# A change to a kernel

A Trainium2 kernel in raw Bass. Each change is traced through the code before it is run; then its result is given, and at the end why.

## The inputs

From the reference program:

~~~python
D_MODEL = 1024
BATCH = 1
SEQ = 256
DEPTH = 1
DEC_BATCH = 1
DEC_SEQ = 512
PAST_LEN = 128
D_MIX = D_MODEL
MLA_HEADS = 8
MLA_NOPE = 64
MLA_ROPE = 32
MLA_V = 64
Q_RANK = 256
KV_RANK = 128
DIFF_HEADS = 4
DIFF_HEAD_DIM = 64
DIFF_ROT = DIFF_HEAD_DIM // 4
ROPE_THETA = 500000.0
Q_BLOCK = 128
N_GROUPS = 4
EXPERTS_PER_GROUP = 8
N_EXPERTS = N_GROUPS * EXPERTS_PER_GROUP
TOP_K_IN_GROUP = 2
EXPERT_FF = 256
EPS = 1e-6
D_DIFF_QK = DIFF_HEADS * 2 * DIFF_HEAD_DIM
D_DIFF_V = DIFF_HEADS * 2 * DIFF_HEAD_DIM
SPLIT_POINTS = (Q_RANK, Q_RANK + KV_RANK, Q_RANK + KV_RANK + MLA_ROPE,
                Q_RANK + KV_RANK + MLA_ROPE + D_DIFF_QK,
                Q_RANK + KV_RANK + MLA_ROPE + 2 * D_DIFF_QK)
D_IN = Q_RANK + KV_RANK + MLA_ROPE + 2 * D_DIFF_QK + D_DIFF_V
kernel_name = "hybrid_mla_diffattn_hmoe_encoder"
_drawn_inputs = setup_inputs
def setup_inputs(seed: int = 0) -> dict:
    key = jax.random.key(seed)
    ks = jax.random.split(key, 24)
    L = DEPTH
    def w(k, shape, fan_in):
        return jax.random.normal(k, shape, jnp.float32) * (fan_in ** -0.5)
    def gain(k, shape):
        return 1.0 + 0.02 * jax.random.normal(k, shape, jnp.float32)
    return {
        "x_prompt": jax.random.normal(ks[0], (BATCH, SEQ, D_MODEL), jnp.float32),
        "x_sample": jax.random.normal(ks[1], (DEC_BATCH, DEC_SEQ, D_MODEL), jnp.float32),
        "attn_norm": gain(ks[2], (L, D_MODEL)),
        "w_in": w(ks[3], (L, D_MODEL, D_IN), D_MODEL),
        "q_norm": gain(ks[4], (L, Q_RANK)),
        "w_uq": w(ks[5], (L, Q_RANK, MLA_HEADS * (MLA_NOPE + MLA_ROPE)), Q_RANK),
        "kv_norm": gain(ks[6], (L, KV_RANK)),
        "w_ukv": w(ks[7], (L, KV_RANK, MLA_HEADS * (MLA_NOPE + MLA_V)), KV_RANK),
        "diff_lq1": 0.1 * jax.random.normal(ks[8], (L, DIFF_HEAD_DIM), jnp.float32),
        "diff_lk1": 0.1 * jax.random.normal(ks[9], (L, DIFF_HEAD_DIM), jnp.float32),
        "diff_lq2": 0.1 * jax.random.normal(ks[10], (L, DIFF_HEAD_DIM), jnp.float32),
        "diff_lk2": 0.1 * jax.random.normal(ks[11], (L, DIFF_HEAD_DIM), jnp.float32),
        "diff_subln": gain(ks[12], (L, 2 * DIFF_HEAD_DIM)),
        "w_out": w(ks[13], (L, D_MIX, D_MODEL), D_MIX),
        "ffn_norm": gain(ks[14], (L, D_MODEL)),
        "router_group": w(ks[15], (L, D_MODEL, N_GROUPS), D_MODEL),
        "router_group_bias": 0.01 * jax.random.normal(ks[16], (L, N_GROUPS), jnp.float32),
        "router_expert": w(ks[17], (L, D_MODEL, N_EXPERTS), D_MODEL),
        "router_expert_bias": 0.01 * jax.random.normal(ks[18], (L, N_EXPERTS), jnp.float32),
        "w_gate": w(ks[19], (L, N_EXPERTS, D_MODEL, EXPERT_FF), D_MODEL),
        "w_up": w(ks[20], (L, N_EXPERTS, D_MODEL, EXPERT_FF), D_MODEL),
        "w_down": w(ks[21], (L, N_EXPERTS, EXPERT_FF, D_MODEL), EXPERT_FF),
        "final_norm": gain(ks[22], (D_MODEL,)),
    }
def setup_inputs(seed=0):
    import zlib
    import numpy as np
    out = dict(_drawn_inputs(seed))
    spreads = {}
    factors = {'q_norm': 4.303,
     'kv_norm': 5.174,
     'diff_lk1': 39.951,
     'diff_lq2': 38.404,
     'router_group_bias': 38.384,
     'router_expert_bias': 16.583,
     'final_norm': 7.959,
     'diff_subln': 8.0,
     'ffn_norm': 6.256}
    for name, (base, spread) in spreads.items():
        noise = np.random.default_rng([zlib.crc32(name.encode()), seed]).standard_normal(out[name].shape)
        drawn = base * np.exp(spread * noise) if base else spread * noise
        out[name] = __import__('jax').numpy.asarray(drawn.astype(out[name].dtype))
    for name, factor in factors.items():
        out[name] = (out[name] * factor).astype(out[name].dtype)
    return out
~~~

## The kernel

This version passes the check below. Parts that the changes do not touch are left out, as marked.

~~~python
import math
from contextlib import ExitStack
import numpy as np
import concourse.bass as bass
from concourse import mybir
P = 128
D = 1024
S_PROMPT, S_SAMPLE = 256, 512
T = S_PROMPT + S_SAMPLE
NT = T // P
DC = D // P
Q_RANK, KV_RANK, ROPE = 256, 128, 32
# ... lines 13 to 20 left out
NE = NG * EPG
# ... lines 22 to 27 left out
SLOTS = 64
NBLK = T // SLOTS
RING = 6
NGRP = -(-NE // RING)
YBUF = 3
# ... lines 33 to 36 left out
for _n, _w in (("ident", P), ("upper", P), ("cos_m", 4 * 16), ("sin_m", 4 * 16), ("cos_d", 4 * 8),
# ... lines 38 to 43 left out
def constants():
# ... lines 45 to 48 left out
    put("ident", np.eye(P))
    put("upper", np.triu(np.ones((P, P)), 1))
    for rot, cn, sn in ((ROPE, "cos_m", "sin_m"), (ROT, "cos_d", "sin_d")):
        half = rot // 2
        inv = np.float32(THETA) ** (-np.arange(half, dtype=np.float32) / np.float32(half))
        ang = np.arange(S_SAMPLE, dtype=np.float32)[:, None] * inv.astype(np.float32)[None, :]
        put(cn, np.cos(ang).reshape(4, P, half).transpose(1, 0, 2))
        put(sn, np.sin(ang).reshape(4, P, half).transpose(1, 0, 2))
# ... lines 57 to 59 left out
    put("steps", SLOTS * np.arange(1, NBLK))
    put("pack", 16.0 ** np.arange(RING))
    put("eps", EPS)
    put("iota_slot", np.arange(P) % SLOTS)
# ... lines 64 to 66 left out
    put("y_off", 4 * T + np.arange(P)[:, None] // SLOTS)
# ... lines 68 to 79 left out
N_UNITS = len(UNITS)
# ... lines 81 to 98 left out
def build(nc, A):
# ... lines 100 to 107 left out
    with ExitStack() as ctx:
# ... lines 109 to 112 left out
        psum = ctx.enter_context(nc.psum_tensor("banks", [P, 8, 512], f32))
        def bank(b):
            return psum[:, b, :]
# ... lines 116 to 118 left out
            def take(self, words):
                a = self.at
                self.at += words
                assert self.at <= self.end, (self.at, self.end)
                return arena[:, a:a + words]
# ... lines 124 to 145 left out
        def is_last(g, s):
            return isinstance(g, int) and g * RING + s == NE - 1
# ... lines 148 to 154 left out
        ident = const("ident")
# ... lines 156 to 165 left out
        rs = k.take(NT)
# ... lines 167 to 180 left out
        rope_t = m.take(4 * P)
        kpe_t = m.take(4 * 16 + ROPE)
        junk = m.take(512).bitcast(bf16)
        junk_l = m.take(192).bitcast(bf16)
        lam_in = m.take(4 * DD)
        lam_t = m.take(DD)
        lam_s = m.take(4)
        m = Area(M0, WORDS)
        p_tok = [m.take(1024).rearrange("p (a n) -> p a n", a=2) for _ in range(3)]
        pT = [m.take(1024).rearrange("p (a k n) -> p a k n", a=2, k=4) for _ in range(2)]
        od = [m.take(512).rearrange("p (q n) -> p q n", q=4) for _ in range(2)]
        mx = m.take(8).rearrange("p (u a) -> p u a", a=2)
        nbias = m.take(8).rearrange("p (u a) -> p u a", a=2)
        l_sum = m.take(12).rearrange("p (u a) -> p u a", a=2)
        rl = m.take(12).rearrange("p (u a) -> p u a", a=2)
        cmix = m.take(2)
        so = m.take(8)
        ro = m.take(8)
        junk_o = m.take(64).bitcast(bf16)
        m = Area(M0, WORDS)
# ... lines 201 to 207 stand in the diff
        m1_all = m.take(NT * NE).rearrange("p (t e) -> p t e", t=NT)
        m2_all = m.take(NT * NE).rearrange("p (t e) -> p t e", t=NT)
        macc = m.take(NT * NE).rearrange("p (t e) -> p t e", t=NT)
        r_g = m.take(3 * NG)
        r_e = m.take(4 * NE)
        slot_f = m.take(2)
        rank_f = m.take(2)
# ... lines 215 to 221 stand in the diff
        pk = m.take(NGRP * RING)
        logit = m.take(NT * (NG + NE)).rearrange("p (t e) -> p t e", t=NT)
        m = Area(WORDS - DC * (NG + NE) - DC, WORDS)
        w_r = m.take(DC * (NG + NE)).rearrange("p (c n) -> p c n", c=DC)
        gain_cols = m.take(DC)
        packed_i = k.take(2 * NGRP).bitcast(i32)
        ids_sb = const_sb[:, CONST["upper"][0]:CONST["rev_g"][0]].bitcast(u32)[:, 0:NBLK * NE]
        m = Area(M0, WORDS)
        x_pair = [m.take(D) for _ in range(RING // 2 + 1)]
        x_rows = [x_pair[i // 2][(i % 2) * SLOTS:(i % 2 + 1) * SLOTS, :] for i in range(RING + 1)]
        x_eT = [m.take(DC * SLOTS).rearrange("p (c n) -> p c n", c=DC) for _ in range(3)]
        silu_t = m.take(P)
        h_tok = m.take(P)
        h_T = m.take(P)
        m = Area(W0 + SLOT_W, QKV0)
        y_sb = [m.take(512) for _ in range(YBUF + 1)]
        m = Area(QKV0, R0)
        y_rows = m.take(2 * NT * D).rearrange("p (i d) -> p i d", i=2 * NT)
        gain_fin = m.take(D)
        junk_e = m.take(512).bitcast(bf16)
# ... lines 242 to 253 left out
        dve_chain = sem("dve_chain")
# ... lines 255 to 299 left out
        h2_stored = [sem(f"h2_stored{i}") for i in range(2)]
# ... lines 301 to 310 left out
        select_ready = sem("select_ready")
        chosen_psum = sem("chosen_psum")
        chosen_rows = sem("chosen_rows")
# ... lines 314 to 326 left out
        id_ready = sem("id_ready")
        rows_in = [sem(f"rows_in{i}") for i in range(RING + 1)]
        xeT_psum = sem("xeT_psum")
# ... lines 330 to 368 left out
        def members(g):
            return range(min(RING, NE - g * RING)) if isinstance(g, int) else range(RING)
        def rsqrt(engine, link, scratch, dst, src, n, scale):
            x, hx, t = (scratch[:, i * 8:i * 8 + n] for i in range(3))
            link(engine.tensor_scalar(x, src, scale, EPS, ALU.mult, ALU.add))
            link(engine.tensor_scalar(dst.bitcast(i32), x.bitcast(i32), -0.5, float(MAGIC), ALU.mult, ALU.add))
            link(engine.tensor_scalar(hx, x, -0.5, None, ALU.mult))
            for step in range(3):
                link(engine.tensor_tensor(t, dst, dst, ALU.mult))
                link(engine.tensor_tensor(t, t, hx, ALU.mult))
                if engine is nc.gpsimd:
                    link(engine.tensor_scalar(t, t, 1.5, None, ALU.add))
                    last = engine.tensor_tensor(dst, t, dst, ALU.mult)
                else:
                    last = engine.scalar_tensor_tensor(dst, t, 1.5, dst, ALU.add, ALU.mult)
# ... lines 384 to 387 left out
        def _(sp):
            sp.dma_start(gain_in, A["attn_norm"].rearrange("o (p c) -> (o p) c", c=DC)).then_inc(gain_loaded, 16)
            sp.dma_start(xgT[:, 0, :, :], A["xT"][:, 0, :, :]).then_inc(xT_in[0], 16)
            for i, what in enumerate((win_in[0], win0_rest_in)):
                c = slice(i * DC // 2, (i + 1) * DC // 2)
# ... lines 393 to 416 left out
            sp.dma_start(ids_dram.rearrange("(b r e) o -> r b (e o)", b=NBLK, e=NE),
                         yids_sb[0:SLOTS, :].rearrange("r (b e) -> r b e", b=NBLK)).then_inc(ids_zeroed, 16)
# ... lines 419 to 421 left out
            def load_expert(g, s):
# ... lines 423 to 425 left out
                later = not isinstance(g, int) or g > 0 and not last
                def paced(what, slot, back):
                    if later:
                        turn = g + (slot - back) // RING + 1
                        sp.wait_ge(what[(slot - back) % RING], 16 * turn)
                        sp.sem_inc(waited, 1)
                if later:
                    sp.wait_ge(last_done, e - RING + 1)
                    sp.sem_inc(waited, 1)
# ... lines 435 to 459 left out
            sp.wait_ge(chosen_psum, 1)
            load_expert(NGRP - 1, members(NGRP - 1)[-1])
            sp.wait_ge(ids_scattered, 2 * NT * 16)
            for h in range(2):
                sp.dma_start(yids_sb[h * SLOTS:(h + 1) * SLOTS, NE:].rearrange("r (b e) -> r b e", e=NE),
# ... lines 465 to 487 left out
            for h in range(2):
                sp.wait_ge(final_ready, NT + h)
                half = slice(h * 512, (h + 1) * 512)
                sp.dma_start(out[:, half], y_rows[:, 2 * NT - 2, half]).then_inc(out_stored, 16)
            sp.wait_ge(out_stored, (NT + 1) * 16)
        @block.gpsimd
        def _(pool):
            chain = [0]
            def link(ins):
                chain[0] += 1
                ins.then_inc(pool_chain, 1)
                pool.wait_ge(pool_chain, chain[0])
            def rotary(x1, x2, cos, sin, t, shape):
# ... lines 501 to 506 left out
                chain[0] += 4
                pool.wait_ge(pool_chain, chain[0])
                link(pool.tensor_tensor(x1, a[0], a[1], ALU.subtract))
                return pool.tensor_tensor(x2, a[2], a[3], ALU.add)
            def angle(name, t, half):
                tt = t if t < 2 else t - 2
                return const(name)[:, tt * half:(tt + 1) * half].unsqueeze(1)
# ... lines 514 to 578 left out
            for t in range(NT):
                pool.wait_ge(h2_ready, t + 1)
                pool.dma_start(h2_dram[t * P:(t + 1) * P, :], h2[t % 2]).then_inc(h2_stored[t % 2], 16)
# ... lines 582 to 585 left out
            pool.wait_ge(h2_stored[0], 3 * 16)
            pool.wait_ge(h2_stored[1], 3 * 16)
            def await_count(what, count):
                pool.wait_ge(what, count)
                pool.sem_inc(waited, 1)
            def gather(i, ids, column, ready, count):
                pool.tensor_copy(id_cur[0:SLOTS, i:i + 1], ids[0:SLOTS, bass.ds(column, 1)]).then_inc(ready, 1)
                await_count(ready, count)
                pool.indirect_dma_start(x_rows[i], None, h2_dram,
                                        bass.IndirectOffsetOnAxis(ap=id_cur[0:SLOTS, i:i + 1], axis=0),
                                        bounds_check=T - 1, oob_is_err=False).then_inc(rows_in[i], 16)
            def scatter(i, column, ready, count):
                pool.tensor_copy(yid_cur[:, i:i + 1], yids_sb[:, bass.ds(column, 1)]).then_inc(ready, 1)
                await_count(ready, count)
                pool.indirect_dma_start(y_dram, bass.IndirectOffsetOnAxis(ap=yid_cur[:, i:i + 1], axis=0), y_sb[i],
                                        None, bounds_check=4 * T - 1, oob_is_err=False).then_inc(y_stored[i], 16)
            def gather_main(g, s):
                e = g * RING + s
                if not isinstance(g, int) or e >= RING:
                    await_count(xeT_psum, e - RING + 1)
                gather(s % RING, ids_main, e, id_ready, e + 1)
            EX, YX = RING, YBUF
            AHEAD, BEHIND = 4, YBUF + 1
            def store_last(words, s, e):
                n, before = extras(words, s)
                await_count(y_out, e + before + n + 2)
                scatter(s % YBUF, n * NE + e, yid_ready, e + 1)
            def store_part(words, s, e):
                n, before = extras(words, s)
                with pool.If(n > 0):
                    await_count(y_out, e + before + n + 1)
                    part = nc.s_assert_within(n - 1, 0, NBLK - 2, skip_runtime_bounds_check_because="0 < n < NBLK")
                    scatter(YX, part * NE + e, e_yid, before + n)
            def rows_group(g):
                words = load_counts(pool, g)
                if not isinstance(g, int) or g:
                    words_before = load_counts(pool, g - 1)
                for s in members(g):
                    e = g * RING + s
                    if s >= BEHIND:
                        store_last(words, s - BEHIND, e - BEHIND)
                    elif not isinstance(g, int) or g:
                        store_last(words_before, s - BEHIND + RING, e - BEHIND)
                    n, before = extras(words, s)
                    with pool.If(n > 0):
                        await_count(e_xeT_psum, before + 1)
                        gather(EX, ids_sb, NE + e, e_id, before + 1)
                    if not isinstance(g, int) or e + AHEAD < NE:
                        gather_main(g, s + AHEAD)
                    if s:
                        store_part(words, s - 1, e - 1)
                    elif not isinstance(g, int) or g:
                        store_part(words_before, RING - 1, e - 1)
                    with pool.If(n > 1):
                        with pool.Fori(0, n - 1) as j:
                            c = before + j + 1
                            await_count(e_xeT_psum, c + 1)
                            more = nc.s_assert_within(j, 0, NBLK - 3, skip_runtime_bounds_check_because="j + 1 < n < NBLK")
                            gather(EX, ids_sb, (more + 2) * NE + e, e_id, c + 1)
# ... lines 645 to 654 stand in the diff
            rows_group(0)
            with pool.Fori(1, NGRP - 2) as g:
                rows_group(g)
            rows_group(NGRP - 2)
            words, words_before = rows_group(NGRP - 1)
            store_part(words, members(NGRP - 1)[-1], NE - 1)
            for e in range(NE - BEHIND, NE):
                s = e - (NGRP - 1) * RING
                store_last(*((words, s) if s >= 0 else (words_before, s + RING)), e)
            for i in range(YBUF):
                pool.wait_ge(y_stored[i], len(range(i, NE, YBUF)) * 16)
            pool.sem_inc(all_stored, 1)
        @block.scalar
        def _(act):
            chain = [0]
            def link(ins):
                chain[0] += 1
                ins.then_inc(act_chain, 1)
                act.wait_ge(act_chain, chain[0])
            def square(t):
# ... lines 675 to 678 left out
            def proj_evac(mm):
# ... lines 680 to 687 left out
                elif g < 3:
# ... lines 689 to 695 left out
                act.activation(dst, src, ACT.Copy, scale=rs[:, t:t + 1]).then_inc(proj_out, 1)
# ... lines 697 to 704 left out
            def cT_evac(t):
# ... lines 706 to 708 left out
                for j in range(3):
                    gain = gain_q[:, j:j + 1] if j < 2 else gain_kv
                    last = act.activation(cT[t % 2][:, j * P:(j + 1) * P], bank(2)[:, j * P:(j + 1) * P],
                                          ACT.Copy, scale=gain)
                last.then_inc(cT_ready, 1)
            def q_evac(t):
# ... lines 715 to 719 left out
                act.activation(q_tok, both, ACT.Copy, scale=rs_c[:, 2 * t:2 * t + 1]).then_inc(q_out, 1)
            def kT_evac(t):
                act.wait_ge(qkT_psum, t + 1)
                act.activation(kT[0:QK, :, t * P:(t + 1) * P],
                               psum[0:QK, 5:7, :].rearrange("p b (h n) -> p (b h) n", n=P),
                               ACT.Copy).then_inc(kT_ready, 1)
# ... lines 726 to 747 left out
            for i in range(N_UNITS + 4):
# ... lines 749 to 759 left out
                if 0 <= u < N_UNITS and is_mla(u):
# ... lines 761 to 763 left out
                    act.activation(pT[u % 2][:, 1, 0:nt, :],
                                   bank(4 + tau % 2)[:, 0:nt * P].rearrange("p (k n) -> p k n", n=P),
                                   ACT.Copy).then_inc(pT_act, 1)
                u = i - 1
                if 0 <= u < N_UNITS and is_mla(u):
                    act.wait_ge(rl_ready, u + 1)
                    p = p_tok[u % 3][:, 1, 0:UNITS[u][1] * P]
                    act.activation(p, p, ACT.Copy, scale=rl[:, u % 6, 1:2]).then_inc(p1_normed, 1)
                u = i - 3
                if 0 <= u < N_UNITS:
# ... lines 774 to 776 left out
                    if is_mla(u):
                        act.activation(aT[:, j, (seq0 + qt) * P:(seq0 + qt + 1) * P], o, ACT.Copy).then_inc(o_mla, 1)
                    else:
# ... lines 780 to 782 left out
                        act.activation(od[b % 2][:, qt, :], o, ACT.Copy, scale=rl[:, u % 6, 0:1]).then_inc(o_diff, 1)
# ... lines 784 to 790 left out
            def ffn_rms(t):
                half = ss_c[:, 2 * t:2 * t + 1]
                link(act.activation(half, half, ACT.Identity, bias=const("eps"), scale=1.0 / D))
                act.activation(rs[:, t:t + 1], ss_c[:, 2 * t + 1:2 * t + 2], ACT.Sqrt, bias=half,
                               scale=1.0 / D).then_inc(rms2_ready, 1)
            def x2T_evac(t):
                act.wait_ge(x2T_psum, 2 * t + 1)
                if t:
                    act.wait_ge(logits, t)
                act.activation(x2T[:, 0:DC // 2, :], bank(4).rearrange("p (c n) -> p c n", n=P), ACT.Copy).then_inc(x2T_act, 1)
            def ffn_norm(t):
                act.wait_ge(norm_ready, t + 1)
                if t >= 2:
                    act.wait_ge(h2_stored[t % 2], 16 * (t // 2))
                act.activation(h2[t % 2].rearrange("n (c p) -> n c p", c=DC), x_tok[:, t, :].rearrange("n (p c) -> n c p", c=DC),
                               ACT.Copy, scale=rs[:, t:t + 1]).then_inc(h2_ready, 1)
            act.wait_ge(odT_ready, 8)
            for t in range(NT):
                ffn_square(t, 0)
                if t == NT - 1:
                    x2T_evac(t)
                ffn_square(t, 1)
                ffn_rms(t)
# ... lines 814 to 823 stand in the diff
            def silu(k):
                act.wait_ge(gu_done, k + 1)
                act.activation(silu_t, bank(1)[:, 0:P], ACT.Silu).then_inc(silu_done, 1)
            def y_last(g, s):
                e = g * RING + s
                act.wait_ge(last_done, e + 1)
                if not isinstance(g, int) or e >= YBUF:
                    act.wait_ge(y_stored[s % YBUF], (g * (RING // YBUF) + s // YBUF) * 16)
                act.activation(y_sb[s % YBUF], bank(4), ACT.Copy).then_inc(y_out, 1)
            def y_part(c):
                with act.If(c > 0):
                    act.wait_ge(y_stored[YBUF], 16 * c)
                    act.sem_inc(waited, 1)
                act.wait_ge(part_done, c + 1)
                act.activation(y_sb[YBUF], bank(4), ACT.Copy).then_inc(y_out, 1)
            def act_group(g):
                words = load_counts(act, g)
                for s in members(g):
                    e = g * RING + s
                    n, before = extras(words, s)
                    silu(e + before)
                    if not isinstance(g, int) or e >= 1:
# ... lines 846 to 851 left out
            act.sem_inc(y_out, 1)
# ... lines 853 to 858 left out
            with act.If(before + n > 0):
                act.wait_ge(y_stored[YBUF], 16 * (before + n))
                act.sem_inc(waited, 1)
            act.sem_inc(all_stored, 1)
            act.activation(rs[:, NT - 1:NT], const("eps"), ACT.Sqrt, bias=const("eps"), scale=1.0).then_inc(act_chain, 1)
            chain[0] += 1
            act.wait_ge(act_chain, chain[0])
            for t in range(NT):
                act.wait_ge(y_added, t + 1)
                link(act.activation(junk_e, x_fin[:, t, :], ACT.Square, accum_out=ss[:, t:t + 1]))
                act.activation(rs[:, t:t + 1], ss[:, t:t + 1], ACT.Sqrt, bias=const("eps"), scale=1.0 / D).then_inc(rms_ready, 1)
        @block.vector
        def _(dve):
            chain = [0]
            def link(ins):
                chain[0] += 1
                ins.then_inc(dve_chain, 1)
                dve.wait_ge(dve_chain, chain[0])
# ... lines 877 to 894 left out
            def norm_x(t):
                dve.wait_ge(ss_ready, t + 1)
                rsqrt(dve, link, nw, rs[:, t:t + 1], ss[:, t:t + 1], 1, 1.0 / D).then_inc(rs_ready, 1)
# ... lines 898 to 903 left out
            for i in range(25):
                if i == 8:
# ... lines 906 to 910 left out
                    dve.sem_inc(lam_ready, 1)
# ... lines 912 to 942 left out
            for i in range(N_UNITS + O_LAG + 1):
                if i < N_UNITS:
                    u = i
                    nt = UNITS[u][1]
                    for a in range(2):
# ... lines 948 to 950 left out
                        dve.reduce_max(mx[:, u % 4, a:a + 1], bank(2 * (u % 2) + a)[:, 0:nt * P], X_).then_inc(dve_chain, 1)
                        chain[0] += 1
                    dve.wait_ge(dve_chain, chain[0])
# ... lines 954 to 956 left out
                if 0 <= u < N_UNITS:
# ... lines 958 to 966 left out
                    else:
                        link(dve.scalar_tensor_tensor(cmix[:, 0:1], l_sum[:, u % 6, 0:1], neglam, rl[:, u % 6, 1:2], ALU.mult, ALU.mult))
                        p = p_tok[u % 3]
                        dve.scalar_tensor_tensor(p[:, 0, 0:nt * P], p[:, 1, 0:nt * P], cmix[:, 0:1], p[:, 0, 0:nt * P],
                                                 ALU.mult, ALU.add).then_inc(p_mixed, 1)
# ... lines 972 to 993 left out
            gain_eT = gain_rows.unsqueeze(2).to_broadcast([P, DC, SLOTS])
            def residual(t, h):
                dve.wait_ge(oproj, 2 * t + h + 1)
                x = x_tok[:, t, h * 512:(h + 1) * 512]
                dve.tensor_tensor(x, x, bank(2 * (t % 2) + h), ALU.add).then_inc(x2_ready, 1)
# ... lines 999 to 1003 left out
            def norm(t):
                dve.wait_ge(rms2_ready, t + 1)
                dve.reciprocal(rs[:, t:t + 1], rs[:, t:t + 1]).then_inc(norm_ready, 1)
# ... lines 1007 to 1010 left out
            def route(t):
# ... lines 1012 to 1014 left out
                link(dve.scalar_tensor_tensor(logit[:, t, :], bank(logit_bank(t))[:, 0:NG + NE], rs[:, t:t + 1], bias_r,
                                              ALU.mult, ALU.add))
# ... lines 1017 to 1023 left out
                link(dve.tensor_tensor(masked.rearrange("p (g e) -> p g e", g=NG), el.rearrange("p (g e) -> p g e", g=NG),
                                       far.unsqueeze(2).to_broadcast([P, NG, EPG]), ALU.add))
# ... lines 1026 to 1029 left out
                link(dve.scalar_tensor_tensor(second, m1_all[:, t, :], -3e38, masked, ALU.mult, ALU.add))
# ... lines 1031 to 1034 left out
            def total(t):
                if t == 0:
                    dve.tensor_tensor(macc[:, t, :], m1_all[:, t, :], m2_all[:, t, :], ALU.add).then_inc(masks, 1)
                else:
                    link(dve.tensor_tensor(macc[:, t, :], macc[:, t - 1, :], m1_all[:, t, :], ALU.add))
                    dve.tensor_tensor(macc[:, t, :], macc[:, t, :], m2_all[:, t, :], ALU.add).then_inc(masks, 1)
                dve.wait_ge(masks, 3 * t + 3)
            def place(t):
                if t:
                    dve.wait_ge(id_psum, t)
                for i, mask in enumerate((m1_all, m2_all)):
                    dve.tensor_scalar(slot_of[:, i, 0, :], mask[:, t, :], const("pair_off")[:, 2 * t + i:2 * t + i + 1], None, ALU.mult)
                    dve.tensor_scalar(slot_of[:, i, 1, :], mask[:, t, :], const("tok_off")[:, t:t + 1], None, ALU.mult)
                dve.wait_ge(ranks, t + 1)
                rank = bank(6)[:, P:P + NE]
                for i, mask in enumerate((m1_all, m2_all)):
                    dve.tensor_tensor_reduce(r_e[:, i * NE:(i + 1) * NE], rank, mask[:, t, :], 1.0, 0.0, ALU.mult, ALU.add,
                                             rank_f[:, i:i + 1]).then_inc(dve_chain, 1)
                    chain[0] += 1
                dve.wait_ge(dve_chain, chain[0])
                for i in range(2):
                    dve.tensor_scalar(onehot[:, i, :], const("iota_slot"), rank_f[:, i:i + 1], None,
# ... lines 1057 to 1073 stand in the diff
                                             ALU.add, slot_f[:, i:i + 1]).then_inc(dve_chain, 1)
                    chain[0] += 1
                dve.wait_ge(dve_chain, chain[0])
                dve.scalar_tensor_tensor(slot_u[:, 2 * t:2 * t + 2], rank_f, float(NE), slot_f, ALU.mult,
                                         ALU.add).then_inc(slots_ready, 1)
                dve.wait_ge(slots_ready, t + 1)
            residual(0, 0)
            residual(0, 1)
            for t in range(NT):
                x2T_evac(t)
                norm(t)
                route(t)
                if t < NT - 1:
                    total(t)
                    residual(t + 1, 0)
                place(t)
                choose(t)
                if t < NT - 1:
                    slots(t)
                    residual(t + 1, 1)
            dve.wait_ge(id_psum, NT)
# ... lines 1095 to 1104 stand in the diff
            dve.wait_ge(counts_psum, 1)
            link(dve.tensor_copy(cnt[0:1, :], bank(2)[0:1, 0:NE]))
            link(dve.memset(extra[0:1, :], 0.0))
            ov = over[0:1, :].rearrange("o (e k) -> o e k", e=NE)
            link(dve.tensor_tensor(ov, cnt[0:1, :].unsqueeze(2).to_broadcast([1, NE, NBLK - 1]),
                                   const("steps")[0:1, :].unsqueeze(1).to_broadcast([1, NE, NBLK - 1]), ALU.is_gt))
            link(dve.reduce_sum(extra[0:1, 0:NE], ov, X_))
            by_group = extra[0:1, :].rearrange("o (g s) -> o g s", s=RING)
            pk3 = pk[0:1, :].rearrange("o (g s) -> o g s", s=RING)
            link(dve.tensor_tensor(pk3, by_group, const("pack")[0:1, :].unsqueeze(1).to_broadcast([1, NGRP, RING]), ALU.mult))
            link(dve.reduce_sum(r_e[0:1, 0:NGRP], pk3, X_))
            link(dve.reduce_sum(r_e[0:1, 16:16 + NGRP], by_group, X_))
            bg = over[0:1, 0:NGRP * NGRP].rearrange("o (g h) -> o g h", g=NGRP)
            link(dve.tensor_tensor(bg, const("before_g")[0:1, :].rearrange("o (g h) -> o g h", g=NGRP),
                                   r_e[0:1, 16:16 + NGRP].unsqueeze(1).to_broadcast([1, NGRP, NGRP]), ALU.mult))
            link(dve.reduce_sum(r_e[0:1, NGRP:2 * NGRP], bg, X_))
            link(dve.tensor_copy(packed_i[0:1, :], r_e[0:1, 0:2 * NGRP]))
            dve.sem_inc(counts_ready, 1)
            def ids_further():
                rest = slice(NE, NBLK * NE)
                dve.wait_ge(ids_loaded, 32)
                dve.tensor_scalar(ids_sb[0:SLOTS, rest], yids_sb[0:SLOTS, rest], 1, None, ALU.logical_shift_right).then_inc(dve_chain, 1)
                chain[0] += 1
                dve.wait_ge(dve_chain, chain[0])
                dve.tensor_scalar(yids_sb[:, rest], yids_sb[:, rest], 2.0, const("map_rows")[:, 1:2], ALU.mult,
                                  ALU.add).then_inc(ids_ready, 1)
# ... lines 1131 to 1134 left out
            def gate_values():
# ... lines 1136 to 1139 left out
                link(dve.scalar_tensor_tensor(nw[:, 0:NT], second, 1.0, nw[:, 0:NT], ALU.add, ALU.mult))
# ... lines 1141 to 1151 left out
            def dve_group(g):
                words = load_counts(dve, g)
                for s in members(g):
# ... lines 1155 to 1158 left out
                    if isinstance(g, int) and e == 0:
                        ids_further()
                    if not isinstance(g, int) or e + 1 < NE:
                        dve.wait_ge(xeT_psum, e + 2)
# ... lines 1163 to 1174 left out
            def combine(t):
                dve.wait_ge(yrows_in[t], 16)
                x = x_fin[:, t, :]
                link(dve.scalar_tensor_tensor(x, y_rows[:, 2 * t, :], gates[:, 2 * t:2 * t + 1], x, ALU.mult, ALU.add))
                if t == 0:
                    dve.wait_ge(y1_in, 16)
                dve.scalar_tensor_tensor(x, y_rows[:, 2 * t + 1, :], gates[:, 2 * t + 1:2 * t + 2], x, ALU.mult,
                                         ALU.add).then_inc(y_added, 1)
            def final(t):
                dve.wait_ge(rms_ready, t + 1)
                link(dve.reciprocal(rs[:, t:t + 1], rs[:, t:t + 1]))
                for half in ([slice(0, D)] if t < NT - 1 else [slice(0, 512), slice(512, D)]):
                    dve.scalar_tensor_tensor(y_rows[:, 2 * t, half], x_fin[:, t, half], rs[:, t:t + 1], gain_fin[:, half],
# ... lines 1188 to 1196 left out
        def _(pe):
            def proj(mm, half):
                g, t = divmod(mm, 6)
                if half == 0:
# ... lines 1201 to 1204 left out
                elif mm == 0:
                    pe.wait_ge(win0_rest_in, 16)
                w = group_w(g)
                for c in range(4 * half, 4 * half + 4):
                    last = nc.tensor.matmul(bank(mm % 2)[:, 0:GROUP_COLS[g]], xgT[:, t, c, :], w[:, c, :],
                                            start=(c == 0), stop=(c == DC - 1))
                if half == 1:
                    last.then_inc(proj_done, 1)
            def latent_transpose(t):
# ... lines 1214 to 1218 left out
                for j in range(3):
                    last = nc.tensor.transpose(bank(2)[:, j * P:(j + 1) * P], c_tok[t % 3][:, j * P:(j + 1) * P], ident)
# ... lines 1221 to 1235 left out
            def head_transpose(t):
# ... lines 1237 to 1239 left out
                for b, src in ((3, q_tok), (5, k_tok)):
                    for h in range(HEADS):
                        last = nc.tensor.transpose(bank(b + h // 4)[0:QK, (h % 4) * P:(h % 4 + 1) * P],
                                                   src[:, h * QK:(h + 1) * QK], ident)
                last.then_inc(qkT_psum, 1)
            def diff_transpose(mm):
# ... lines 1246 to 1249 left out
                for h in range(DH):
                    last = nc.tensor.transpose(bank(7)[:, h * P:(h + 1) * P], qk_tok[mm % 2][:, h * P:(h + 1) * P], ident)
# ... lines 1252 to 1265 left out
            def score(u):
                seq0, nt, kind, j, qt = UNITS[u]
                tok = slice((seq0 + qt) * P, (seq0 + qt + 1) * P)
                keys = slice(seq0 * P, (seq0 + nt) * P)
# ... lines 1270 to 1275 left out
                else:
                    for k in range(nt // 2):
                        cols = slice(k * 2 * P, (k + 1) * 2 * P)
                        here = slice((seq0 + 2 * k) * P, (seq0 + 2 * k + 2) * P)
                        for a in range(2):
                            rows = slice(a * DD, (a + 1) * DD)
# ... lines 1282 to 1285 left out
            def wait_bank_read(tau):
                if tau >= 2:
# ... lines 1288 to 1290 left out
                    elif a:
# ... lines 1292 to 1294 left out
            def transpose_p(u):
# ... lines 1296 to 1301 left out
                for a in range(2 if is_mla(u) else 1):
                    tau = TURN[("p", u, a)]
                    wait_bank_read(tau)
                    for kt in range(nt):
                        last = nc.tensor.transpose(bank(4 + tau % 2)[:, kt * P:(kt + 1) * P],
                                                   p_tok[u % 3][:, a, kt * P:(kt + 1) * P], ident)
# ... lines 1308 to 1329 left out
            def transpose_o(u):
# ... lines 1331 to 1334 left out
                for qt in range(nt):
                    last = nc.tensor.transpose(bank(4 + tau % 2)[:, qt * P:(qt + 1) * P], od[b % 2][:, qt, :], ident)
# ... lines 1337 to 1358 left out
            for i in range(N_UNITS + O_LAG + 1):
# ... lines 1360 to 1368 left out
                if i in (N_UNITS + 1, N_UNITS + 3):
                    half = (i - N_UNITS) // 2
                    out_part(0, range(half * DC, (half + 1) * DC))
            def x2_transpose(t, h):
# ... lines 1373 to 1375 left out
                for c in range(DC // 2):
                    at = (h * DC // 2 + c) * P
                    last = nc.tensor.transpose(bank(4 + h)[:, c * P:(c + 1) * P], x_tok[:, t, at:at + P], ident)
# ... lines 1379 to 1387 left out
                    last = nc.tensor.matmul(bank(logit_bank(t))[:, 0:NG + NE], x2T[:, c, :], w_r[:, c, :],
                                            start=(c == 0), stop=(c == DC - 1))
                if h == 1:
                    last.then_inc(logits, 1)
            def rank(t):
                out = bank(6)[:, P:P + NE]
                if t < NT - 1:
                    pe.wait_ge(masks, 3 * t + 1)
                if t:
                    pe.wait_ge(onehot_ready, 2 * t)
                    pe.wait_ge(masks, 3 * t)
                    nc.tensor.matmul(out, ones, macc[:, t - 1, :], start=True, stop=False)
                pe.wait_ge(masks, 3 * t + 1)
                nc.tensor.matmul(out, const("upper"), m1_all[:, t, :], start=(t == 0), stop=False)
                pe.wait_ge(masks, 3 * t + 2)
                nc.tensor.matmul(out, const("upper"), m2_all[:, t, :], start=False, stop=True).then_inc(ranks, 1)
            def place(t):
                table = bank(7)[:, 0:2 * NE]
                pe.wait_ge(onehot_ready, 2 * t + 2)
                for i in range(2):
                    last = nc.tensor.matmul(table, onehot[:, i, :], slot_of[:, i, :, :].rearrange("p w e -> p (w e)"),
# ... lines 1409 to 1417 stand in the diff
            for t in range(1, NT):
                out_part(t, range(0, 3))
                if t >= 2:
                    place(t - 2)
                x2_transpose(t - 1, 0)
                x2_transpose(t - 1, 1)
                out_part(t, range(3, 6))
                router(t - 1, 0)
                router(t - 1, 1)
                out_part(t, range(6, 13))
                rank(t - 1)
                out_part(t, range(13, 16))
            x2_transpose(NT - 1, 0)
            place(NT - 2)
# ... lines 1432 to 1440 stand in the diff
            nc.tensor.matmul(counts, ones, m2_all[:, NT - 1, :], start=False, stop=True).then_inc(counts_psum, 1)
            place(NT - 1)
            choose(NT - 1).then_inc(chosen_psum, 1)
            def rows_transpose(b, i, chunks):
                for c in chunks:
                    half = slice((i % 2) * SLOTS, (i % 2 + 1) * SLOTS)
                    last = nc.tensor.transpose(bank(b)[:, c * SLOTS:(c + 1) * SLOTS],
                                               x_rows[i][:, c * P:(c + 1) * P], ident[half, half])
                return last
            def gate_up(b, i, w):
                w = w[:, 0:4096].rearrange("p (g c n) -> p g c n", g=2, c=DC)
                for c in range(DC):
                    for h in range(2):
                        last = nc.tensor.matmul(bank(b)[h * SLOTS:(h + 1) * SLOTS, 0:2 * P].rearrange("p (g n) -> p g n", g=2),
                                                x_eT[i][:, c, :], w[:, :, c, h * P:(h + 1) * P],
                                                start=(c == 0), stop=(c == DC - 1))
                return last
            def down(w, h):
                w = w[:, 4096:6144].rearrange("p (j n) -> p j n", j=2)
                for j in range(2):
                    last = nc.tensor.matmul(bank(4)[h * SLOTS:(h + 1) * SLOTS, :], h_T[:, j * SLOTS:(j + 1) * SLOTS],
                                            w[:, j, h * 512:(h + 1) * 512], start=(j == 0), stop=(j == 1))
                return last
            def await_count(what, count):
# ... lines 1465 to 1471 stand in the diff
                rows_transpose(6, RING, range(DC)).then_inc(e_xeT_psum, 1)
            def down_before(k, g, s, done):
                pe.wait_ge(hT_ready, k)
                pe.wait_ge(y_out, k)
                down(weights(g, s % RING), 0)
                down(weights(g, s % RING), 1).then_inc(done, 1)
            def h_transpose(k):
                pe.wait_ge(h_ready, k + 1)
                nc.tensor.transpose(bank(3)[:, 0:P], h_tok, ident).then_inc(hT_psum, 1)
            def down_weights(g, s):
                if not is_last(g, s):
                    await_count(down_loaded[s % RING], 16 * (g + s // RING + 1))
            def pe_group(g):
                first = isinstance(g, int) and g == 0
                if not first:
                    words = load_counts(pe, g)
                for s in members(g):
                    e = g * RING + s
                    if is_last(g, s):
                        pe.wait_ge(last_loaded, 48)
                    else:
                        pe.wait_ge(gate_loaded[s], 16 * (g + 1))
# ... lines 1494 to 1505 stand in the diff
                        down_weights(g, s - 1)
                        down_before(k, g, s - 1, last_done)
                    h_transpose(k)
                    with pe.If(n > 0):
                        down_weights(g, s)
                        with pe.Fori(0, n) as j:
                            transpose_further(before + j)
                            pe.wait_ge(hT_ready, k + j + 1)
                            pe.wait_ge(y_out, k + j + 1)
                            down(weights(g, s), 0)
                            pe.wait_ge(e_xeT, before + j + 1)
                            gate_up(1, 2, weights(g, s)).then_inc(gu_done, 1)
                            down(weights(g, s), 1).then_inc(part_done, 1)
                            h_transpose(k + j + 1)
# ... lines 1520 to 1526 stand in the diff
            words = pe_group(NGRP - 1)
            s = members(NGRP - 1)[-1]
            n, before = extras(words, s)
            down_before(NE + before + n, NGRP - 1, s, last_done)
WEIGHTS = ["attn_norm", "w_in", "w_uq", "w_ukv", "diff_lq1", "diff_lk1", "diff_lq2",
           "diff_lk2", "w_out", "ffn_norm", "w_gate", "w_up", "w_down", "final_norm"]
def kernel(**inputs):
    import concourse.bacc as _bacc
    from concourse.bass_utils import run_bass_kernel_spmd as _run
    nc = _bacc.Bacc("TRN2", target_bir_lowering=False, num_devices=1)
    x = np.concatenate([np.asarray(inputs["x_prompt"])[0], np.asarray(inputs["x_sample"])[0]], axis=0)
    arrays = {
        "x": np.ascontiguousarray(x),
        "xT": np.ascontiguousarray(x.reshape(NT, P, P, DC).transpose(2, 0, 3, 1)),
        "consts": constants(),
        "pairid": np.ascontiguousarray(np.arange(2 * T, dtype=np.uint32).reshape(NT, P, 2).transpose(1, 0, 2).reshape(P, 2 * NT)),
    }
    arrays["gains"] = np.ascontiguousarray(np.concatenate(
        [np.asarray(inputs[n]).reshape(-1, P) for n in ("q_norm", "kv_norm", "diff_subln")], axis=0).T)
    router = np.concatenate([np.asarray(inputs[n])[0] for n in ("router_group", "router_expert")], axis=1)
# ... lines 1547 to 1559 left out
~~~

## The check

Each version is built for the chip and then run in the instruction-level simulator with its race detector on. The run must end, and the outputs must be finite and agree with the reference within bounds. A version can fail by a data race, a semaphore race, a deadlock, NaN or inf, wrong values, a read of memory that it has not written, or a refusal by the build. The simulator fills memory that was never written with NaN and refuses most reads of bytes that still belong to an earlier tile.

## Change 1, to the kernel above

~~~diff
--- before.py
+++ after.py
@@ -201,7 +201,8 @@
         x2T = m.take(D).rearrange("p (c n) -> p c n", c=DC)
         h2 = [m.take(D) for _ in range(2)]
         onehot = m.take(2 * P).rearrange("p (i n) -> p i n", i=2)
-        select = m.take(NT * 2 * SLOTS).rearrange("p (t e n) -> p t e n", t=NT, e=2)
+        select = m.take(NT * SLOTS).rearrange("p (t n) -> p t n", t=NT)
+        x_sel = m.take(512)
         junk_c = m.take(256).bitcast(bf16)
         slot_of = m.take(4 * NE).rearrange("p (i w e) -> p i w e", i=2, w=2)
         ones = m.take(P)
@@ -215,7 +216,7 @@
         bias_r = m.take(NG + NE)
         top = m.take(1)
         max_g, max_1, max_2 = (m.take(NT) for _ in range(3))
-        share = m.take(4).rearrange("p (i e) -> p i e", i=2)
+        share = m.take(2)
         cnt = m.take(NE)
         over = m.take(NE * (NBLK - 1))
         extra = m.take(NGRP * RING)
@@ -645,10 +646,10 @@
                             await_count(y_out, e + c + 1)
                             scatter(YX, more * NE + e, e_yid, c)
                 return words, words_before if not isinstance(g, int) or g else None
-            pool.sem_inc(id_ready, 2)
-            gather_main(0, 2)
+            pool.sem_inc(id_ready, 1)
+            gather_main(0, 1)
             note_pairs(NT - 1)
-            for s in range(3, AHEAD):
+            for s in range(2, AHEAD):
                 gather_main(0, s)
             pool.wait_ge(counts_ready, 1)
             pool.wait_ge(ids_ready, 3)
@@ -814,10 +815,8 @@
                 if t < NT - 1:
                     x2T_evac(t)
                 ffn_norm(t)
-            act.wait_ge(h2_stored[0], (NT // 2) * 16)
             act.wait_ge(chosen_psum, 1)
-            act.activation(x_pair[0].rearrange("n (c p) -> n c p", c=DC)[:, :, 0:SLOTS], bank(4).rearrange("n (p c) -> n c p", c=DC),
-                           ACT.Copy).then_inc(chosen_rows, 1)
+            act.activation(x_sel[:, 0:256], bank(4)[:, 0:256], ACT.Copy).then_inc(chosen_rows, 1)
             act.wait_ge(gates_in, 1)
             act.activation(gate_in, gate_in, ACT.Exp).then_inc(gates_exp, 1)
             act.wait_ge(counts_ready, 1)
@@ -1057,17 +1056,13 @@
                                       ALU.is_equal).then_inc(onehot_ready, 1)
             def choose(t):
                 for i, mask in enumerate((m1_all, m2_all)):
-                    dve.tensor_scalar(share[:, i, :], mask[:, t, 0:2], rs[:, t:t + 1], None, ALU.mult).then_inc(dve_chain, 1)
+                    dve.tensor_scalar(share[:, i:i + 1], mask[:, t, 0:1], rs[:, t:t + 1], None, ALU.mult).then_inc(dve_chain, 1)
                     chain[0] += 1
                 dve.wait_ge(dve_chain, chain[0])
                 dve.wait_ge(onehot_ready, 2 * t + 2)
-                for e in range(2):
-                    dve.tensor_scalar(select[:, t, e, :], onehot[:, 0, 0:SLOTS], share[:, 0, e:e + 1], None, ALU.mult).then_inc(dve_chain, 1)
-                    chain[0] += 1
-                dve.wait_ge(dve_chain, chain[0])
-                for e in range(2):
-                    dve.scalar_tensor_tensor(select[:, t, e, :], onehot[:, 1, 0:SLOTS], share[:, 1, e:e + 1], select[:, t, e, :],
-                                             ALU.mult, ALU.add).then_inc(select_ready, 1)
+                link(dve.tensor_scalar(select[:, t, :], onehot[:, 0, 0:SLOTS], share[:, 0:1], None, ALU.mult))
+                dve.scalar_tensor_tensor(select[:, t, :], onehot[:, 1, 0:SLOTS], share[:, 1:2], select[:, t, :],
+                                         ALU.mult, ALU.add).then_inc(select_ready, 1)
             def slots(t):
                 for i, mask in enumerate((m1_all, m2_all)):
                     dve.tensor_tensor_reduce(r_e[:, i * NE:(i + 1) * NE], const("iota_e"), mask[:, t, :], 1.0, 0.0, ALU.mult,
@@ -1095,10 +1090,8 @@
             table = bank(7)[:, 0:2 * NE]
             dve.tensor_scalar(ids_main, table[:, NE:2 * NE], float(T), None, ALU.add).then_inc(ids_ready, 1)
             dve.tensor_scalar(yids_sb[:, 0:NE], table[:, 0:NE], 2.0, const("y_off"), ALU.mult, ALU.add).then_inc(ids_ready, 1)
-            dve.wait_ge(h2_stored[0], (NT // 2) * 16)
             dve.wait_ge(chosen_psum, 1)
-            dve.tensor_copy(x_pair[0].rearrange("n (c p) -> n c p", c=DC)[:, :, SLOTS:P],
-                            bank(5).rearrange("n (p c) -> n c p", c=DC)).then_inc(chosen_rows, 1)
+            dve.tensor_copy(x_sel[:, 256:512], bank(4)[:, 256:512]).then_inc(chosen_rows, 1)
             slots(NT - 1)
             dve.wait_ge(xeT_psum, 1)
             dve.tensor_tensor(x_eT[0], bank(0).rearrange("p (c n) -> p c n", c=DC), gain_eT, ALU.mult).then_inc(xeT_ready, 1)
@@ -1409,9 +1402,9 @@
                                             start=(t == 0 and i == 0), stop=(t == NT - 1 and i == 1))
                 last.then_inc(id_psum, 1)
             def choose(t):
-                pe.wait_ge(select_ready, 2 * t + 2)
+                pe.wait_ge(select_ready, t + 1)
                 for h in range(2):
-                    last = nc.tensor.matmul(bank(4 + h), select[:, t, :, :].rearrange("p e n -> p (e n)"),
+                    last = nc.tensor.matmul(bank(4)[h * SLOTS:(h + 1) * SLOTS, :], select[:, t, :],
                                             x_tok[:, t, h * 512:(h + 1) * 512], start=(t == 0), stop=(t == NT - 1))
                 return last
             pe.wait_ge(ones_ready, 1)
@@ -1432,9 +1425,11 @@
             x2_transpose(NT - 1, 1)
             router(NT - 1, 0)
             router(NT - 1, 1)
-            for t in range(NT - 1):
+            for t in range(3):
                 choose(t)
             rank(NT - 1)
+            choose(3)
+            choose(4)
             counts = bank(2)[:, 0:NE]
             nc.tensor.matmul(counts, ones, macc[:, NT - 2, :], start=True, stop=False)
             nc.tensor.matmul(counts, ones, m1_all[:, NT - 1, :], start=False, stop=False)
@@ -1465,7 +1460,7 @@
                 pe.wait_ge(what, count)
                 pe.sem_inc(waited, 1)
             def transpose_rows(g, s):
-                await_count(rows_in[s % RING], 16 * (g + s // RING + (s % RING >= 2)))
+                await_count(rows_in[s % RING], 16 * (g + s // RING + (s % RING >= 1)))
                 rows_transpose(0, s % RING, range(DC)).then_inc(xeT_psum, 1)
             def transpose_further(c):
                 await_count(rows_in[RING], 16 * (c + 1))
@@ -1494,12 +1489,11 @@
                         pe.wait_ge(up_loaded[s], 16 * (g + 1))
                     pe.wait_ge(xeT_ready, e + 1)
                     gate_up(1, s % 2, weights(g, s)).then_inc(gu_done, 1)
+                    if not isinstance(g, int) or e + 1 < NE:
+                        transpose_rows(g, s + 1)
                     if first and s == 0:
-                        rows_transpose(0, 1, range(DC)).then_inc(xeT_psum, 1)
                         pe.wait_ge(counts_ready, 1)
                         words = load_counts(pe, g)
-                    elif not isinstance(g, int) or e + 1 < NE:
-                        transpose_rows(g, s + 1)
                     n, before = extras(words, s)
                     k = e + before
                     if not isinstance(g, int) or e:
@@ -1520,7 +1514,13 @@
                 return words
             pe.sem_inc(e_xeT_psum, 1)
             pe.wait_ge(chosen_rows, 2)
-            rows_transpose(0, 0, range(DC)).then_inc(xeT_psum, 1)
+            x_sel_c = x_sel.rearrange("n (p c) -> n c p", c=DC)
+            for c in range(DC):
+                for h in range(2):
+                    half = slice(h * SLOTS, (h + 1) * SLOTS)
+                    last = nc.tensor.matmul(bank(0)[half, c * SLOTS:(c + 1) * SLOTS], x_sel_c[half, c, :], ident[half, half],
+                                            start=True, stop=True)
+            last.then_inc(xeT_psum, 1)
             pe_group(0)
             with pe.Fori(1, NGRP - 1) as g:
                 pe_group(g)
~~~

### Trace

1. Hunks in order.
- Areas: `select` becomes [128, NT, 64]; a new `x_sel` of 512 words; `share` is 2 words.
- Pool: `sem_inc(id_ready, 1)`, and expert 1 is gathered too.
- ACT: drops a `h2_stored[0]` wait and copies `bank(4)[:, 0:256]` to `x_sel`.
- DVE `choose`: one expert, one `select_ready` per t.
- DVE copy: drops its `h2_stored[0]` wait and copies `bank(4)[:, 256:512]` to `x_sel`.
- PE `choose`: waits t+1, both halves into bank 4 at partitions 0-63 and 64-127.
- PE order: choose(0..2), rank(5), choose(3), choose(4).
- PE `transpose_rows`: threshold uses `>= 1`; slot 1 goes through it.
- PE start: sixteen 64x64 identity matmuls from `x_sel` into bank 0.

2. Layout, in words from M0. x2T is 0-1024, h2 1024-3072, onehot 3072-3328, select 3328-3712, x_sel 3712-4224, junk_c to 4480, slot_of to 4608, ones to 4736, m1_all to 4928, m2_all to 5120, macc to 5312. The later area puts x_pair at 0-4096 and x_eT[0] at 4096-4608. So x_sel lies under x_rows[6] (x_pair[3], partitions 0-63) and under x_eT[0]. Growth is 128 - 2 = 126 words, and logit now ends at 6185. `w_r` starts at WORDS - 296. WORDS and M0 are left out, so whether logit reaches `w_r` cannot be formed.

3. Can the further gather into x_rows[6] overwrite x_sel before PE reads it? `await_count(e_xeT_psum, 1)` is met early by `pe.sem_inc(e_xeT_psum, 1)`. But Pool first has `pool.wait_ge(ids_ready, 3)`. The third increment is in `ids_further`, which DVE runs after `dve.wait_ge(xeT_psum, 1)`. That count comes from the last identity matmul, so the reads are over. The x_eT[0] write stands behind the same wait.

4. Gather of expert 1 writes x_pair[0], partitions 64-127, over x2T. It reads ids_main, which DVE writes after `dve.wait_ge(id_psum, NT)`. PE gives that count in place(5), after router(5, 1) has read x2T. Pool's own wait for ids_main before the gather is among left-out lines. Rows skipped as out of bounds keep finite x2T data. h2_dram is complete through `h2_stored` at 48 on both semaphores, which Pool waits for.

5. Counts. id_ready is 1 after the sem_inc and 2 after the copy for e=1, and `await_count(ready, e + 1)` asks 2. Then e=2 asks 3 and e=3 asks 4. For rows_in, e=1 asks 16*(0+0+1)=16, the first gather into slot 1. For e=6 (s=6, slot 0) it is 16*(0+1+0)=16, the first into slot 0. For e=7 it is 32, the second into slot 1. A middle group g=3, s=1 (e=19) asks 64, the fourth gather into slot 1 (1, 7, 13, 19). The last, e=31 with g=5, s=1, asks 96, the sixth. All match.

6. Does PE stall at transpose_rows(0, 1), now ahead of `pe.wait_ge(counts_ready, 1)`? It needs only the gather of e=1, which needs ids_main and no later PE work. counts_psum was given earlier, and DVE continues from xeT_psum 1. Bank 0 was read by DVE before `pe.wait_ge(xeT_ready, 1)` passed. No cycle.

7. Selection. select_ready rises once per t after a linked multiply, and PE asks t+1, so choose(5) asks 6. The `h` groups write different quadrants of bank 4, so their start flags clear different bits; K is 128 for both. Bank 4 was evacuated before router(5), through its left-out wait on x2T_act. The rank move touches bank 6 only, and rank(5) still precedes place(5), whose `onehot_ready` 12 depends on it.

8. Index check. Partition h*64+n of x_sel holds slot n, columns d = h*512 + 8p' + c. The matmul yields bank 0 [h*64+p', c*64+n], so p = h*64+p' and d = 8p+c, the same map that h2 gives. Operands start at partitions 0 or 64, K=64, M=64, N=64, all fp32. The values agree with the wanted x_eT[0].

9. Those matmuls alternate row tiles 0 and 64 in one bank. The Trainium skill's PSUM page quotes the vendor that different row tiles may not access one bank at once, while its own measured collision is for one bank and one quadrant. Here h=0 writes quadrants 0-1 and h=1 quadrants 2-3. This is a possible, unproven conflict.

10. The evacuation of bank 4. ACT: `act.wait_ge(chosen_psum, 1)` then a read of `bank(4)[:, 0:256]`. DVE: `dve.wait_ge(chosen_psum, 1)` then a read of `bank(4)[:, 256:512]`. Is there an order between the two? Each increments `chosen_rows` and only PE waits on it. ACT's preceding printed instructions wait on nothing DVE gives after chosen_psum, and the reverse also holds. Before the change ACT read bank 4 and DVE read bank 5, so the pair was apart.

11. Do they meet in time? place(5) lets DVE do two small table ops while PE runs choose(5), two fp32 matmuls of 512 columns. DVE is therefore probably already parked at chosen_psum, and ACT, done with ffn_norm(5), too. One increment wakes both, and each streams 256 columns over all 128 partitions. The Trainium skill's PSUM page says that ScalarE-read with VectorE-read on one bank and quadrant raises PSUM_COLLISION, disjoint columns included, and returns wrong data. Nothing closes this one.

12. The removed h2_stored waits: x_sel does not lie on h2 (1024-3072), and later gathers into x_rows[2..5] are guarded by Pool's own waits. Removing them exposes nothing.

13. Weighing. Counts, indices, reuse of x_sel and progress all hold on the printed lines. The unordered ACT and DVE reads of bank 4 are met first, right after choose(5). The row tiles in bank 0 come next as a weaker risk, then the unseen space for logit. The remaining doubt is whether the check reports a conflict of two reads. The forecast is a PSUM bank conflict between ACT and DVE on bank 4.

Verdict before the run: it fails with a data race (chance of passing: 33 in 100).

### Result

The version failed with a data race.

~~~text
PsumBankConflict: PSUM bank conflict (core 0): Activation READ(banks) and the earlier DVE READ(banks) both use PSUM bank 4, partitions 0-31, and nothing orders them: the earlier instruction is DVE instruction #750 and engine Activation is only synchronized with DVE instructions through #747.
Prior Instruction I-7244 : DVE TensorCopy wait:S[chosen_psum]>=1 out=[dt.float32@arena_set+50444:[[53200, 128], [1, 256]]] in=[dt.float32@banks_set+2304:[[4096, 128], [1, 256]]]  update:S[chosen_rows]++1
Current Instruction I-4934 : ACT Activation wait:S[chosen_psum]>=1 out=[dt.float32@arena_set+50188:[[53200, 128], [1, 256]]] in=[dt.float32@banks_set+2048:[[4096, 128], [1, 256]], 0, 1, 0] func=ActivationFunctionType.Copy  update:S[chosen_rows]++1
~~~

## Trying a fix

Steps 10 and 11 found this. The message's earlier DVE read #750 (`bank(4)[:, 256:512]`) and the current Activation read (`bank(4)[:, 0:256]`) both wait only for `chosen_psum`. A repair must order them; `chosen_rows` already marks ACT's completion, so DVE can wait for it.

~~~diff
--- before.py
+++ after.py
@@ -1092,4 +1092,5 @@
             dve.tensor_scalar(yids_sb[:, 0:NE], table[:, 0:NE], 2.0, const("y_off"), ALU.mult, ALU.add).then_inc(ids_ready, 1)
             dve.wait_ge(chosen_psum, 1)
+            dve.wait_ge(chosen_rows, 1)
             dve.tensor_copy(x_sel[:, 256:512], bank(4)[:, 256:512]).then_inc(chosen_rows, 1)
             slots(NT - 1)
~~~

DVE now reads bank 4 only after ACT's copy has completed. Its own increment of `chosen_rows` comes after its wait, so the count of 1 can only be ACT's, and PE still waits for 2. ACT needs nothing that DVE issues after this point, so no cycle forms. No space changes. What remains is a hidden second fault: the row tiles in bank 0 or the unseen room for `logit`. A pass is likely. Chance of passing: 80 in 100.

The patched version passed the check.

The run confirms that ordering DVE's read behind ACT's cures the fault; the patched version was not run on a chip. It gives up the overlap of the two copies. "must order them" is too strong: one engine reading partitions 0-63 and the other 64-127 would keep them in different quadrants. "ACT needs nothing" holds only up to its copy: `act.wait_ge(counts_ready, 1)`, after it, needs later DVE work.

## Why change 1 failed

The deciding rule is in the message and in the Trainium skill's PSUM page: different engines may not touch one bank and quadrant at once, two reads included. That page measured the error and wrong data in colliding reads on trn2, so overlapping reads would raise that error and mostly return wrong data on a chip too (not run). Before the change the same two engines could run side by side after the same semaphore, but on two different banks.

The trace in hindsight. The forecast was right, and by the true cause: step 10 found the missing order and step 11 the rule that makes two reads a conflict. The result settles step 13's doubt whether the check reports two reads. It also closes step 2's space doubt: the message puts `x_sel` at word 50188 of a 53200-word row, so M0 is 50188 - 3712 = 46476 and logit ends at 52661, below 53200 - 296 = 52904 if WORDS is 53200. The alternating row tiles of step 9 stand in the patched version too; its pass settles nothing for the chip. Steps 4 and 7 leaned on left-out lines for Pool's `ids_main` wait and for the earlier evacuation of bank 4.

To carry over. When a change packs results from two PSUM banks into one, recheck every pair of accesses to it by different engines that nothing orders, whatever semaphores they wait for: split columns of one bank and quadrant still conflict, even when both only read.
